# A change to a kernel

A Trainium2 kernel in Tile. Each change is traced through the code before it is run; then its result is given, and at the end why.

## The inputs

From the reference program:

~~~python
D_MODEL = 2048
BATCH = 1
SEQ = 256
DEPTH = 1
DEC_BATCH = 8
DEC_SEQ = 8
PAST_LEN = 2048
PAGE_SIZE = 128
D_CONV = D_MODEL // 2
D_SSM = D_MODEL - D_CONV
CONV_WIDTH = 31
SSM_GROUP_CH = 16
N_SSM_GROUPS = D_SSM // SSM_GROUP_CH
SSM_STATE = 64
D_FF = ((8 * D_MODEL // 3 + 255) // 256) * 256
D_IN = 2 * D_CONV + D_SSM
EPS = 1e-6
DT_MIN = 1e-3
DT_MAX = 1e-1
kernel_name = "hymba_conformer_conv_s5_decode_step"
_first_inputs = setup_inputs
_narrow_inputs = setup_inputs
~~~

The reference program's inputs, by name, type and shape:

~~~text
x_prompt: float32 [1, 256, 2048]
x_sample: float32 [8, 8, 2048]
state_conv: float32 [1, 8, 30, 1024]
state_ssm_re: float32 [1, 8, 64, 64]
state_ssm_im: float32 [1, 8, 64, 64]
norm_mix: float32 [1, 2048]
w_in: float32 [1, 2048, 3072]
conv_w: float32 [1, 31, 1024]
conv_b: float32 [1, 1024]
conv_ln_g: float32 [1, 1024]
conv_ln_b: float32 [1, 1024]
ssm_A_re: float32 [1, 64, 64]
ssm_A_im: float32 [1, 64, 64]
ssm_log_dt: float32 [1, 64]
ssm_B_re: float32 [1, 64, 64, 16]
ssm_B_im: float32 [1, 64, 64, 16]
ssm_C_re: float32 [1, 64, 16, 64]
ssm_C_im: float32 [1, 64, 16, 64]
ssm_D: float32 [1, 1024]
w_glu: float32 [1, 1024, 1024]
gnorm_conv: float32 [1, 1024]
gnorm_ssm: float32 [1, 1024]
w_out: float32 [1, 2048, 2048]
norm_ffn: float32 [1, 2048]
w_ffn_gate: float32 [1, 2048, 5632]
w_ffn_up: float32 [1, 2048, 5632]
w_ffn_down: float32 [1, 5632, 2048]
norm_final: float32 [2048]
~~~

## The kernel

This version passes the check below. Parts that the changes do not touch are left out, as marked.

~~~python
import math
from contextlib import ExitStack, contextmanager
import concourse.bass as bass
import concourse.tile as tile
from concourse import mybir
from concourse._compat import with_exitstack
F32 = mybir.dt.float32
F32R = mybir.dt.float32r
I32 = mybir.dt.int32
AF = mybir.ActivationFunctionType
OP = mybir.AluOpType
PSUM = bass.MemoryType.PSUM
DRAM = bass.MemoryType.DRAM
NTOK = 320
EPS = 1e-6
MAGIC = 12582912.0
BASE = 1000000
ORDER = (("s", 0), ("s", 1), ("c", 0), ("c", 1), ("c", 2), ("c", 3))
S0, S1 = (8 * ORDER.index(("s", i)) + 8 for i in range(2))
E_AT = {3: ("bbe", 1024), 6: ("convy", 0), 7: ("convy", 1024)}
PT_BUFS = 2
N_CBLK = 1
P_POST = 32
PLAN = ([(w, b, 3 + b, 4 + 1.2 * i + d) for i, b in enumerate((0, 1, 3, 6, 7))
         for w, d in (("v", 0), ("pre", 0.6))]
        + [x for b in range(4) for x in (("e", b, S0, S0 + 2 + b),)
           + ((("v", (2, 4, 5)[b], S0, S0 + 2 + b), ("pre", (2, 4, 5)[b], S0, S0 + 2.6 + b))
              if b < 3 else ())]
        + [("scan", 0, S0, S0 + 6)]
        + [("w", b, S0, S0 + 4 + b) for b in range(2)]
        + [("e", b, S1, S1 + 2 + b - 4) for b in range(4, 8)]
        + [("scan", 1, S1, S1 + 6)]
        + [x for b in range(8) for x in (("post", b, S1, P_POST + 1.5 * b),)
           + ((("w", b + 2, S1, P_POST - 2 + 1.5 * b),) if b < 6 else ())])
J_LN = 13
P_RMIX = 0.58
S_COPY = 65
P_LN = 62
SEQ = ("glu", "ssm", "conv")
P_GELU = 29
P_STATES = 4.37
S_CONV = [24, 24, 32, 32, 40, 40, 48, 48]
A_CONV = [25, 26, 33, 34, 41, 42, 49, 50]
P_CONV = [29, 31, 38, 40, 50, 53, 57, 60]
DMA_AHEAD = 9
RAW_BUFS = 4
ET = 2
VW = 2
N_UBUF = 2
UW = 656
PREP_AHEAD = 2
@with_exitstack
def kernel_body(ctx: ExitStack, tc: tile.TileContext,
                       x_prompt, x_sample, state_conv, state_ssm_re, state_ssm_im,
                       norm_mix, w_in, conv_w, conv_b, conv_ln_g, conv_ln_b,
                       ssm_A_re, ssm_A_im, ssm_log_dt, ssm_B_re, ssm_B_im, ssm_C_re, ssm_C_im,
                       ssm_D, w_glu, gnorm_conv, gnorm_ssm, w_out, norm_ffn, w_ffn_gate,
                       w_ffn_up, w_ffn_down, norm_final,
                       y_prompt, y_sample, ncv_p, nre_p, nim_p, ncv_s, nre_s, nim_s):
    nc = tc.nc
    V, A, G, T, SP = nc.vector, nc.scalar, nc.gpsimd, nc.tensor, nc.sync
    SLOT = 1000
    @contextmanager
    def when(slot):
        old = tc.cur_priority
        tc.cur_priority = int(BASE + slot * SLOT)
        yield
        tc.cur_priority = old
    const = ctx.enter_context(tc.tile_pool(name="const", bufs=1))
    rawp = ctx.enter_context(tc.tile_pool(name="rawp", bufs=RAW_BUFS))
    hlp = ctx.enter_context(tc.tile_pool(name="hlp", bufs=3))
    bigp = ctx.enter_context(tc.tile_pool(name="bigp", bufs=1))
    tmp = ctx.enter_context(tc.tile_pool(name="tmp", bufs=4))
    dram = ctx.enter_context(tc.tile_pool(name="dram", bufs=1, space=DRAM))
    psm = ctx.enter_context(tc.tile_pool(name="psm", bufs=5, space=PSUM))
    pss = ctx.enter_context(tc.tile_pool(name="pss", bufs=2, space=PSUM))
    def mm_tile():
        return psm.tile([128, NTOK], F32, tag="mm", name="mm")
    def sx_tile(shape):
        return pss.tile(shape, F32, tag="sx", name="sx")
    def cx_tile(shape):
        return pss.tile(shape, F32, tag="cx", name="cx", bufs=1)
    class Group:
        def __init__(self, srcs, nk, rhs, done):
            self.srcs, self.nk, self.rhs, self.done = srcs, nk, rhs, done
# ... lines 86 to 89 left out
    def add_group(*a, **kw):
        g = Group(*a, **kw)
        groups.append(g)
        for k0 in range(0, g.nk, 2):
            subs.append((g, k0))
    def emit_dma(i):
        g, k0 = subs[i]
        r = rawp.tile([128, 2, 512], F32, tag="raw", name="raw")
        for w, row0, col0, n, off in g.srcs:
            SP.dma_start(r[:, :, off:off + n],
                         w[row0 + k0 * 128:row0 + (k0 + 2) * 128, col0:col0 + n]
                         .rearrange("(k p) n -> p k n", p=128))
        raws[i] = r
    def emit_prep(i):
        g, k0 = subs[i]
        src = raws.pop(i)
        hi = hlp.tile([128, 2, 512], F32R, tag="hi", name="hi")
        lo = hlp.tile([128, 2, 512], F32R, tag="lo", name="lo")
        A.activation(hi, src, AF.Copy)
        V.tensor_tensor(lo, src, hi.bitcast(F32), op=OP.subtract)
        hls[i] = (hi, lo)
# ... lines 111 to 135 left out
    ident = const.tile([128, 128], F32, name="ident")
    ii = tmp.tile([128, 128], I32, tag="t", name="ii")
    G.iota(ii, pattern=[[1, 128]], base=0, channel_multiplier=-1)
    V.tensor_scalar(ident, ii, 0.0, None, op0=OP.is_equal)
    dmask = const.tile([128, 16], F32, name="dmask")
    im = tmp.tile([128, 16], I32, tag="t", name="im")
    G.iota(im, pattern=[[-1, 16]], base=0, channel_multiplier=1)
    V.tensor_scalar(dmask, im, 112.0, None, op0=OP.is_equal)
    ones1k = const.tile([128, 128], F32, name="ones1k")
    V.memset(ones1k, 1.0 / 1024.0)
    big = bigp.tile([128, 2, 16, NTOK], F32R, tag="big40", name="xhl")
    xh, xl = big[:, 0], big[:, 1]
    xTd = dram.tile([128, 16, NTOK], F32, name="xTd")
    tok = [(0, 128, x_prompt[0, 0:128, :]), (128, 128, x_prompt[0, 128:256, :]),
           (256, 64, x_sample.rearrange("b t d -> (b t) d"))]
    def r_tile(name):
        return const.tile([128, NTOK], F32, name=name, tag="R", bufs=2)
# ... lines 153 to 155 left out
    PV = const.tile([128, 72], F32, name="PV")
    convw = const.tile([128, 8, 32], F32, name="convw")
    G.memset(convw[:, :, 31:32], 0.0)
    def pv(i):
        return PV[:, i:i + 1]
    NMIX, NFFN, CB, LNG, LNB, GNC, GNS = 0, 16, 32, 40, 48, 56, 64
    cpool = ctx.enter_context(ExitStack())
    convp = cpool.enter_context(tc.tile_pool(name="convp", bufs=1))
    spool = ctx.enter_context(ExitStack())
    s5 = spool.enter_context(tc.tile_pool(name="s5", bufs=1))
    convy = convp.tile([128, 8, NTOK], F32, name="convy")
    def sm_tile(shape, name):
        return s5.tile(shape, F32, name=name, tag="sm", bufs=4)
    late = {}
    pvn = tmp.tile([56, 128], F32, tag="t", name="pvn")
    dummy = const.tile([1, 2], F32, name="dummy")
# ... lines 172 to 174 left out
    xearly = bigp.tile([128, 3, 1536], F32, tag="h20", name="xearly")
# ... lines 176 to 179 left out
    def load_x(cb):
        c0, n = xcols[cb]
        if c0 < 1536:
            t = xearly.rearrange("p b c -> p (b c)")[:, 3 * c0:3 * (c0 + n)]
        else:
            t = convp.tile([128, 1536], F32, name="xb", tag="wide")
        t = t.rearrange("p (j c) -> p j c", j=3)
        SP.dma_start(t[:, 0:2, :], xpv[:, :, c0:c0 + n])
        SP.dma_start(t[:64, 2, :], xsv[:, c0:c0 + n])
        xview[cb] = t
    nmn = tmp.tile([16, 128], F32, tag="t", name="nmn")
    def load_params():
        r0 = 0
        for src, n in pv_rows[1:]:
            SP.dma_start(pvn[r0:r0 + n], src.rearrange("l (r c) -> (l r) c", c=128))
            r0 += n
        late["cwn"] = s5.tile([128, 1024], F32, tag="ww", name="cwn", bufs=VW)
        SP.dma_start(late["cwn"][:31], conv_w[0])
    ssq = const.tile([128, 3, 5], F32, name="ssq")
    V.memset(ssq, 1.0)
    warm = sx_tile([128, 128])
    def x_block(cb):
        c0, w = xcols[cb]
        t = xview[cb]
        for kk in range(w // 128):
            k = c0 // 128 + kk
            with when(k / 2 - 2):
                ps = (cx_tile if k % 3 == 2 else sx_tile)([128, NTOK])
                for j, (t0, n, _) in enumerate(tok):
                    T.transpose(ps[:, t0:t0 + n], t[:n, j, kk * 128:(kk + 1) * 128], ident[:n, :n])
                if k == 0:
                    p = sx_tile([128, 16])
                    T.transpose(p, nmn, ident[:16, :16])
                    V.tensor_copy(PV[:, 0:16], p)
                A.activation(xh[:, k, :], ps, AF.Copy, scale=pv(NMIX + k))
                V.scalar_tensor_tensor(xl[:, k, :], ps, pv(NMIX + k), xh[:, k, :].bitcast(F32),
                                       op0=OP.mult, op1=OP.subtract)
                xr = convy[:, k % 8, :]
                nc.any.tensor_copy(xr, ps)
            with when(k):
                SP.dma_start(xTd[:, k, :], xr)
        with when(2):
            for j, (t0, n, _) in enumerate(tok):
                scr = s5.tile([128, 512], F32, name="sqx", tag="t2", bufs=1)
                A.activation(scr[:n, :w], t[:n, j, :], AF.Square, accum_out=ssq[:n, j, cb:cb + 1])
    def channel_vectors():
        with when(13):
            p = sx_tile([128, 56])
            T.transpose(p, pvn, ident[:56, :56])
            V.tensor_copy(PV[:, 16:72], p)
            for h in range(2):
                ps = sx_tile([128, 4, 31])
                for c in range(4):
                    T.transpose(ps[:, c, :], late["cwn"][:31, (4 * h + c) * 128:(4 * h + c + 1) * 128],
                                ident[:31, :31])
                V.tensor_copy(convw[:, 4 * h:4 * h + 4, 0:31], ps)
    def newton_rsqrt(dst, v, t):
        V.tensor_scalar(dst.bitcast(I32), v.bitcast(I32), -0.5, 1597463007.0,
                        op0=OP.mult, op1=OP.add)
        for _ in range(4):
            V.tensor_tensor(t, dst, dst, op=OP.mult)
            V.scalar_tensor_tensor(t, t, -0.5, v, op0=OP.mult, op1=OP.mult)
            V.scalar_tensor_tensor(dst, t, 1.5, dst, op0=OP.add, op1=OP.mult)
    def rstd_bcast(dst, v):
        g, t = (tmp.tile([128, 3], F32, name=n, tag="rt", bufs=4) for n in ("rg", "rt"))
        newton_rsqrt(g, v, t)
        ps = sx_tile([128, NTOK])
        for j, (t0, n, _) in enumerate(tok):
            T.matmul(ps[:, t0:t0 + n], g[:n, j:j + 1].to_broadcast([n, 128]), ident[:n, :n],
                     start=True, stop=True)
        V.tensor_copy(dst, ps)
    def token_mean(src, n_ch):
        ps = sx_tile([128, 3])
        for j, (t0, n, _) in enumerate(tok):
            T.matmul(ps[:n, j:j + 1], src[:, t0:t0 + n], ones1k[:, 0:1], start=True, stop=True)
        v = tmp.tile([128, 3], F32, name="rv", tag="rt", bufs=4)
        V.memset(v[64:128, 2:3], 1.0)
        V.tensor_scalar(v[:, 0:2], ps[:, 0:2], 1024.0 / n_ch, EPS, op0=OP.mult, op1=OP.add)
        V.tensor_scalar(v[:64, 2:3], ps[:64, 2:3], 1024.0 / n_ch, EPS, op0=OP.mult, op1=OP.add)
        return v
    def x_rstd():
        v = tmp.tile([128, 3], F32, name="rv", tag="rt", bufs=4)
        V.reduce_sum(v, ssq, axis=mybir.AxisListType.X)
        V.tensor_scalar(v, v, 1.0 / 2048.0, EPS, op0=OP.mult, op1=OP.add)
        rstd_bcast(Rmix, v)
    ubufs = [convp.tile([128, UW], F32, name=f"ubuf{i}") for i in range(N_UBUF)]
# ... lines 266 to 268 left out
    ysum = convp.tile([128, NTOK], F32, name="ysum")
    sc_dram = state_conv[0].rearrange("b t c -> (b t) c")
    us_ = {}
    tapw = convp.tile([128, 8, 4, 8], F32, name="tapw")
    tapd = dram.tile([1024, 32], F32, name="tapd")
    blkmask = const.tile([128, 32], F32, name="blkmask")
    def conv_taps():
        bi = tmp.tile([128, 32], I32, tag="t", name="bi")
        G.iota(bi, pattern=[[-4, 32]], base=0, channel_multiplier=1)
        bf = tmp.tile([128, 32], F32, tag="t", name="bf")
        V.tensor_copy(bf, bi)
        V.scalar_tensor_tensor(bf, bf, -3.0, bf, op0=OP.add, op1=OP.mult)
        V.tensor_scalar(blkmask, bf, 0.0, None, op0=OP.is_le)
        SP.dma_start(tapd.rearrange("(n p) k -> p n k", p=128), convw)
        SP.dma_start(tapw, bass.AP(tensor=tapd.tensor, offset=tapd.offset,
                                   ap=[[8, 128], [4096, 8], [1024, 4], [1, 8]]))
    cw_ = {}
    def conv_weights(c):
        w = convp.tile([128, 4, 8, 32], F32, name="cw", bufs=1)
        V.tensor_tensor(w, tapw[:, c, :, :, None].to_broadcast([128, 4, 8, 32]),
                        blkmask[:, None, None, :].to_broadcast([128, 4, 8, 32]), op=OP.mult)
        cw_[c] = w
    def conv_chunk(c):
        u = us_.pop(c)
        traced.add(("conv", c))
        stn = convp.tile([120, 2, 128], F32, name="stn", bufs=1)
        SP.dma_start(stn, sc_dram[:, c * 128:(c + 1) * 128]
                     .rearrange("(h r) c -> r h c", h=2))
        win_ = u[:, 350:654].rearrange("p (b t) -> p b t", t=38)
        A.activation(win_[:, :, 30:38], u[:, 286:350].rearrange("p (b t) -> p b t", t=8), AF.Copy)
        pc = sx_tile([128, 368])
        ps = pc[:, 0:240].rearrange("p (h r) -> p h r", h=2)
        for h in range(2):
            T.transpose(ps[:, h, :], stn[:, h, :], ident[:120, :120])
        A.activation(win_[:, :, 0:30], ps.rearrange("p h (b t) -> p (h b) t", t=30), AF.Copy)
        ps = pc[:94, 240:368]
        T.transpose(ps, u[:, 256:350], ident)
        uo = convp.tile([94, 128], F32, name="uo", bufs=1)
        A.activation(uo, ps, AF.Copy)
        SP.dma_start(ncv_p[0, 0, :, c * 128:(c + 1) * 128], uo[0:30])
        SP.dma_start(ncv_s[0, :, 22:30, c * 128:(c + 1) * 128], uo[30:94])
        ub = convp.tile([128, 4, UW - 24], F32, name="ub", tag="wide")
        for b in range(4):
            SP.dma_start(ub[:, b, :],
                         bass.AP(tensor=u.tensor, offset=u[32 * b:32 * b + 32].offset,
                                 ap=[[u.ap[0][0], 32], [8, 4], [1, UW - 24]]))
        cw = cw_.pop(c)
        with when(P_CONV[c]):
            acc = cx_tile([128, NTOK])
            for k in range(8):
                for b in range(4):
                    T.matmul(acc[32 * b:32 * b + 32, 0:256], cw[:, b, k, :], ub[:, b, k:k + 256],
                             start=(k == 0), stop=False, skip_group_check=True)
            for k in range(8):
                for b in range(4):
                    T.matmul(acc[32 * b:32 * b + 32, 256:320].rearrange("p (b t) -> p b t", t=8),
                             cw[:, b, k, :],
                             bass.AP(tensor=ub.tensor, offset=ub[:, b, 350 + k:351 + k].offset,
                                     ap=[list(ub.ap[0]), [38, 8], [1, 8]]),
                             start=False, stop=(k == 7), skip_group_check=True)
            A.activation(convy[:, c, :], acc, AF.Identity, bias=pv(CB + c))
        if c == 0:
            V.tensor_copy(ysum, convy[:, 0, :])
        else:
            V.tensor_tensor(ysum, ysum, convy[:, c, :], op=OP.add)
    us = bigp.tile([128, 5248], F32, tag="h20", name="us")
    uall = us[:, 0:2624].rearrange("p (g j) -> p g j", g=64)
    S = us[:, 2624:5248].rearrange("p (r q j) -> p r q j", r=2, q=32)
    st0 = S[:, :, :, 33:41]
    ud = dram.tile([8, 8, 128, 41], F32, name="ud")
    yd = dram.tile([1024, NTOK], F32, name="yd")
    KTd = dram.tile([8, 15, 16, 128], F32, name="KTd")
    pw = s5.tile([128, 9, 2, 32], F32, name="pw")
    CT = s5.tile([128, 2, 32, 16], F32, name="CT")
    Sn = s5.tile([128, 2, 32, 8], F32, name="Sn")
    hbd = s5.tile([128, 4, 2, 2, 41], F32, name="hbd")
    s_in = s5.tile([128, 4, 8, 41], F32, name="s_in")
    APr = s5.tile([128, 6, 32], F32, name="APr")
    APi = s5.tile([128, 6, 2, 32], F32, name="APi")
    Cblk = [s5.tile([128, 4, 2, 2, 16], F32, name=f"cblk{i}") for i in range(N_CBLK)]
    def cmul(eng, outr, outi, ar, ai, br, bi, t1, t2):
        eng.tensor_tensor(outr, ar, br, op=OP.mult)
        eng.tensor_tensor(t1, ai, bi, op=OP.mult)
        eng.tensor_tensor(outi, ar, bi, op=OP.mult)
        eng.tensor_tensor(t2, ai, br, op=OP.mult)
        eng.tensor_tensor(outr, outr, t1, op=OP.subtract)
        eng.tensor_tensor(outi, outi, t2, op=OP.add)
    def vexp(out, v, t, p_, ki):
        V.tensor_scalar(v, v, -87.0, 88.0, op0=OP.max, op1=OP.min)
        V.tensor_scalar(t, v, 1.4426950408889634, MAGIC, op0=OP.mult, op1=OP.add)
        V.tensor_scalar(t, t, MAGIC, None, op0=OP.subtract)
        V.scalar_tensor_tensor(v, t, -0.693359375, v, op0=OP.mult, op1=OP.add)
        V.scalar_tensor_tensor(v, t, 2.12194440e-4, v, op0=OP.mult, op1=OP.add)
        V.tensor_scalar(ki, t, 127.0, 8388608.0, op0=OP.add, op1=OP.mult)
        V.tensor_scalar(p_, v, 1.0 / 40320.0, None, op0=OP.mult)
        for c in (1.0 / 5040, 1.0 / 720, 1.0 / 120, 1.0 / 24, 1.0 / 6, 0.5, 1.0):
            V.scalar_tensor_tensor(p_, p_, c, v, op0=OP.add, op1=OP.mult)
        V.scalar_tensor_tensor(out, p_, 1.0, ki.bitcast(F32), op0=OP.add, op1=OP.mult)
    an = [sm_tile([32, 128], f"an{i}") for i in range(2)]
    ld = s5.tile([32, 2], F32, name="ld")
    def s5_load():
        SP.dma_start(an[0], ssm_A_re[0].rearrange("(q g) p -> q (g p)", g=2))
        SP.dma_start(an[1], ssm_A_im[0].rearrange("(q g) p -> q (g p)", g=2))
        SP.dma_start(ld, ssm_log_dt[0].rearrange("(q g) -> q g", g=2))
    def s5_load2():
        braw = s5.tile([128, 2, 32, 16], F32, tag="et", name="braw", bufs=ET)
        cn = [s5.tile([128, 8, 64], F32, name=f"cn{i}", tag="et", bufs=ET) for i in range(2)]
# ... lines 376 to 379 left out
        stn = [[sm_tile([128, 128], f"ssn{r}{h}") for h in range(2)] for r in range(2)]
        for r, src in enumerate((state_ssm_re, state_ssm_im)):
            for h in range(2):
                SP.dma_start(stn[r][h], src[0].rearrange("b (q g) p -> b q (g p)", g=2)
# ... lines 384 to 387 left out
    def s5_params():
        dtn = sm_tile([32, 128], "dtn")
        V.tensor_copy(dtn.rearrange("q (g p) -> q g p", g=2),
                      ld[:, :, None].to_broadcast([32, 2, 64]))
        ps = sx_tile([128, 3, 32])
        for i in range(3):
            T.transpose(ps[:, i, :], dtn if i == 2 else an[i], ident[:32, :32])
        prm = s5.tile([128, 1024], F32, name="prm", tag="vw", bufs=VW)
        P = s5p["P"] = prm[:, 0:512].rearrange("p (i q) -> p i q", q=32)
# ... lines 397 to 417 left out
        r2, z2, s2 = P[:, 10:12, :], P[:, 12:14, :], P[:, 14:16, :]
        V.scalar_tensor_tensor(r2[:, 0, :], th, -1.0, th, op0=OP.mult, op1=OP.max)
        V.tensor_scalar(r2[:, 0, :], r2[:, 0, :], -1.0, math.pi / 2, op0=OP.mult, op1=OP.add)
        V.tensor_copy(r2[:, 1, :], th)
# ... lines 422 to 431 left out
        t1, t2 = P[:, 13, :], P[:, 14, :]
# ... lines 433 to 443 left out
        V.tensor_tensor(t2, nr, Ai, op=OP.mult)
        V.tensor_tensor(kim, kim, t2, op=OP.subtract)
# ... lines 446 to 450 left out
        for lo_, n, by in ((4, 2, 6), (0, 4, 4)):
# ... lines 452 to 456 left out
        q8 = s5.tile([128, 6, 2, 32], F32, name="q8", tag="pt1", bufs=PT_BUFS)
        V.tensor_copy(q8[:, 0], pw[:, 0])
        cmul(V, q8[:, 1, 0], q8[:, 1, 1], pw[:, 0, 0], pw[:, 0, 1], pw[:, 0, 0], pw[:, 0, 1],
             w1[:, 0, 0], w1[:, 1, 0])
        b0 = q8[:, 1, 0][:, None, :].to_broadcast([128, 2, 32])
        b1 = q8[:, 1, 1][:, None, :].to_broadcast([128, 2, 32])
        cmul(V, q8[:, 2:4, 0], q8[:, 2:4, 1], q8[:, 0:2, 0], q8[:, 0:2, 1], b0, b1,
             w1[:, 0, :2], w1[:, 1, :2])
        for i in (4, 5):
            p = q8[:, i - 1]
            cmul(V, q8[:, i, 0], q8[:, i, 1], p[:, 0], p[:, 1], p[:, 0], p[:, 1],
                 w1[:, 0, 0], w1[:, 1, 0])
        V.tensor_copy(APr, q8[:, :, 0])
        V.tensor_scalar(APi[:, :, 0], q8[:, :, 1], -1.0, None, op0=OP.mult)
        V.tensor_copy(APi[:, :, 1], q8[:, :, 1])
    def s5_params2():
        kr, kim = s5p["P"][:, 10, :], s5p["P"][:, 11, :]
        z = sm_tile([112, 128], "zr")
        G.memset(z, 0.0)
        for c in Cblk:
            G.memset(c, 0.0)
        G.memset(s_in[:, :, :, 32:33], 0.0)
        G.memset(S[:, :, :, 0:1], 0.0)
        G.memset(hbd, 0.0)
        for b in range(8):
            SP.dma_start(KTd[b, 8:15], z)
        braw, cn, stn = s5_load2()
        krb = kr[:, :, None].to_broadcast([128, 32, 16])
        kib = kim[:, :, None].to_broadcast([128, 32, 16])
        tb = s5.tile([128, 2, 512], F32, name="tb", tag="vw", bufs=VW)
        late["bbe"] = convp.tile([128, 2048], F32, name="bbe", tag="wide")
        Bb = late["Bb"] = late["bbe"][:, 0:1024].rearrange("p (r q c) -> p r q c", r=2, q=32)
        tb0 = tb[:, 0].rearrange("p (q c) -> p q c", q=32)
        tb1 = tb[:, 1].rearrange("p (q c) -> p q c", q=32)
        cmul(V, Bb[:, 0], Bb[:, 1], krb, kib, braw[:, 0], braw[:, 1], tb0, tb1)
        up = s5.tile([64, 2, 32, 16], F32, name="up", tag="ww", bufs=VW)
        for r in range(2):
            for h in range(2):
                ps = sx_tile([64, 4, 128])
                for k in range(4):
                    T.transpose(ps[:, k, :], cn[r][:, 4 * h + k, :], ident)
                for g2, dst in enumerate((CT[:64], up)):
                    A.activation(dst[:, r, 16 * h:16 * h + 16, :]
                                 .rearrange("p (k q) c -> p k q c", k=4),
                                 ps.rearrange("p k (q g c) -> p k q g c", q=4, g=2)[:, :, :, g2, :],
                                 AF.Copy, scale=-1.0 if r else 1.0)
        SP.dma_start(CT[64:128], up)
        for r in range(2):
            ps = sx_tile([128, 2, 128])
            for h in range(2):
                T.transpose(ps[:, h, :], stn[r][h], ident)
            A.activation(st0[:, r].rearrange("p (h q) b -> p h b q", h=2),
                         ps.rearrange("p h (b q) -> p h b q", b=8), AF.Copy)
    Vt, Et, Wt = {}, {}, {}
    def cmul_block(e, o, x, y, shape, op0, op1):
        t = [s5.tile(shape, F32, name="pt1", tag="pt1", bufs=PT_BUFS) for _ in range(2)]
        e.tensor_tensor(o[:, :, 0], x(0), y(0), op=OP.mult)
        e.tensor_tensor(t[0], x(1), y(1), op=OP.mult)
        e.tensor_tensor(o[:, :, 1], x(0), y(1), op=OP.mult)
        e.tensor_tensor(o[:, :, 0], o[:, :, 0], t[0], op=op0)
        e.tensor_tensor(t[1], x(1), y(0), op=OP.mult)
        e.tensor_tensor(o[:, :, 1], o[:, :, 1], t[1], op=op1)
    def pool_v(b):
        v = s5.tile([128, 4, 2, 8, 16], F32, name="vw", tag="vw", bufs=VW)
        Vt[b] = v
        qs, Bb = slice(4 * b, 4 * b + 4), late["Bb"]
        def pb(r):
            return pw[:, 1:9, r, qs].rearrange("p s q -> p q s")[:, :, :, None].to_broadcast([128, 4, 8, 16])
        def bb(r):
            return Bb[:, r, qs, :][:, :, None, :].to_broadcast([128, 4, 8, 16])
        cmul_block(V, v, pb, bb, [128, 4, 8, 16], OP.subtract, OP.add)
    def pool_w(b):
        w = s5.tile([128, 4, 2, 8, 16], F32, name="ww", tag="ww", bufs=VW)
        Wt[b] = w
        qs = slice(4 * b, 4 * b + 4)
        def pb(r):
            return pw[:, 0:8, r, qs].rearrange("p s q -> p q s")[:, :, :, None].to_broadcast([128, 4, 8, 16])
        def cb(r):
            return CT[:, r, qs, :][:, :, None, :].to_broadcast([128, 4, 8, 16])
        cmul_block(V, w, pb, cb, [128, 4, 8, 16], OP.add, OP.subtract)
    def s5_cblk(b):
        cb = Cblk[b % N_CBLK]
        qs = slice(4 * b, 4 * b + 4)
        for g2 in range(2):
            sl = slice(64 * g2, 64 * g2 + 64)
            A.activation(cb[sl, :, :, g2, :], CT[sl, :, qs, :].rearrange("p r q c -> p q r c"), AF.Copy)
    def s5_pre(b):
        v = Vt[b]
        if b in E_AT:
            o, n = E_AT[b]
            e = (convy.rearrange("p c n -> p (c n)") if o == "convy" else late["bbe"])
            e = e[:, n:n + 1024].rearrange("p (q r n) -> p q r n", q=4, r=2)
        else:
            e = s5.tile([128, 4, 2, 128], F32, name="et", tag="et", bufs=ET)
        Et[b] = e
        for h in range(2):
            ps = sx_tile([128, 4, 128])
            for i in range(4):
                T.transpose(ps[:, i, :], v[:, 2 * h + i // 2, i % 2].rearrange("p s c -> p (s c)"), ident)
            A.activation(e[:, 2 * h:2 * h + 2].rearrange("p q r n -> p (q r) n"), ps, AF.Copy)
        cb = Cblk[b % N_CBLK]
        ps = sx_tile([128, 128])
        for q in range(4):
            for r in range(2):
                T.matmul(ps[32 * q:32 * q + 32, :], cb[:, q, r].rearrange("p g c -> p (g c)"),
                         v[:, q, r].rearrange("p s c -> p (s c)"), start=(r == 0), stop=(r == 1))
        ks = sm_tile([128, 128], "ks")
        A.activation(ks, ps, AF.Copy)
        kt_out(b, ks)
    def s_in_evac(b, ps):
        s = s_in[:, b % 4]
        traced.add(("u", b))
        for j0, n, t0 in ((0, 32, 0), (33, 8, 256)):
            V.tensor_tensor(s[:, :, j0:j0 + n].rearrange("p s j -> p j s"),
                            ps[:, t0:t0 + 8 * n].rearrange("p (j s) -> p j s", s=8),
                            Rmix[:, t0:t0 + 8 * n].rearrange("p (j s) -> p j s", s=8), op=OP.mult)
        if b % 4 < 3:
            return
        o = ud[b - 3:b + 1].rearrange("m s (c g) j -> g c (m s) j", g=8)
        for g in range(8):
            SP.dma_start(o[g], s_in[16 * g:16 * g + 16].rearrange("c m s j -> c (m s) j"))
        for m in range(b - 3, b + 1):
            SP.dma_start(uall[:, 8 * m:8 * m + 8, :].rearrange("p g j -> p (g j)"),
                         ud[m].rearrange("s (c g) j -> (s c) (g j)", g=8))
    def s5_e(b):
        e = Et.pop(b)
        assert ("u", b) in traced
        traced.add(("e", b))
        ps = sx_tile([128, 4, 2, 41])
        for q in range(4):
            for g2 in range(2):
                for r in range(2):
# ... lines 589 to 594 left out
    def scan_step(*parts):
        ws = [s5.tile([128, 2, *dst.shape[1:]], F32, name="scw", tag="scw", bufs=2)
              for dst, src, ar, ai in parts]
        for w, (dst, src, ar, ai) in zip(ws, parts):
            V.tensor_tensor(w[:, 0], src, ar, op=OP.mult)
            V.tensor_tensor(w[:, 1], src[:, ::-1], ai, op=OP.mult)
        for i in range(2):
            for w, (dst, src, ar, ai) in zip(ws, parts):
                V.tensor_tensor(dst, dst, w[:, i], op=OP.add)
    def powers(i, h, n):
        qs = slice(8 * h, 8 * h + 8)
        return (APr[:, i, None, qs, None].to_broadcast([128, 2, 8, n]),
                APi[:, i, :, qs, None].to_broadcast([128, 2, 8, n]))
    def s5_scan(h):
        assert all(("e", b) in traced for b in range(4 * h, 4 * h + 4))
        traced.add(("scan", h))
        Ps = [(k, S[:, :, 8 * k:8 * k + 8, 1:33].rearrange("p r q (b i) -> p r q b i", i=4))
              for k in (2 * h, 2 * h + 1)]
# ... lines 613 to 618 left out
        for i in range(3):
            scan_step(*((P[:, :, :, 1:8, i], P[:, :, :, 0:7, 3], *powers(i, k, 7)) for k, P in Ps))
    def s5_sample_states():
        assert all(("e", b) in traced for b in range(8))
        for h in range(2):
            scan_step(*((Sn[:, :, 8 * k:8 * k + 8], st0[:, :, 8 * k:8 * k + 8], *powers(0, k, 8))
                        for k in (2 * h, 2 * h + 1)))
    def s5_states():
        assert ("scan", 0) in traced and ("scan", 1) in traced
        for r, dst in enumerate((nre_p, nim_p)):
            ps = sx_tile([32, 128])
            T.transpose(ps, S[:, r, :, 32], ident)
            o = sm_tile([32, 128], "so32")
            A.activation(o, ps, AF.Copy)
            SP.dma_start(dst[0, 0].rearrange("(q g) p -> q (g p)", g=2), o)
        for r, dst in enumerate((nre_s, nim_s)):
            for h in range(2):
                sg = sm_tile([128, 8, 16], "stg")
                A.activation(sg, Sn[:, r, 16 * h:16 * h + 16, :].rearrange("p q b -> p b q"), AF.Copy)
                ps = sx_tile([128, 128])
                T.transpose(ps, sg.rearrange("p b q -> p (b q)"), ident)
                o = sm_tile([128, 128], "so128")
                A.activation(o, ps, AF.Copy)
                SP.dma_start(dst[0].rearrange("b (q g) p -> b q (g p)", g=2)
                             [:, 16 * h:16 * h + 16, :], o)
    Tt = {}
    def kt_out(b, ks):
        dbc = sm_tile([128, 128], "dbc")
        SP.dma_start(dbc, bass.AP(tensor=ssm_D.tensor, offset=ssm_D.offset + 128 * b,
                                  ap=[[0, 128], [1, 128]]))
        dm = sm_tile([128, 8, 16], "dm")
        V.tensor_tensor(dm, dbc.rearrange("p (g c) -> p g c", g=8),
                        dmask[:, None, :].to_broadcast([128, 8, 16]), op=OP.mult)
        ps = sx_tile([128, 128])
        T.transpose(ps, ks, ident)
        kt = sm_tile([128, 128], "kt")
        V.tensor_tensor(kt, ps, dm.rearrange("p g c -> p (g c)"), op=OP.add)
        SP.dma_start(KTd[b, 0:8], kt)
    def make_t(b):
        ts_ = s5.tile([128, 8, 8, 16], F32, name="tst")
        SP.dma_start(ts_, bass.AP(tensor=KTd.tensor, offset=KTd.offset + b * 15 * 2048,
                                  ap=[[128, 128], [2048, 8], [1, 128]]))
        t2 = s5.tile([128, 8, 8, 16], F32, name="t2", tag="t2", bufs=1)
        A.activation(t2, ts_.rearrange("p t g c -> p g t c"), AF.Copy)
        Tt[b] = t2
    def s5_hbd(b):
        for g2 in range(2):
            sl = slice(64 * g2, 64 * g2 + 64)
            A.activation(hbd[sl, :, :, g2, :], S[sl, :, 4 * b:4 * b + 4, :]
                         .rearrange("p r q j -> p q r j"), AF.Copy)
    def s5_post(b):
        w = Wt.pop(b)
        assert ("scan", b // 4) in traced
        t2 = Tt.pop(b)
        ps = sx_tile([128, 8, 41])
        for q in range(4):
            for r in range(2):
                T.matmul(ps[:, 2 * q:2 * q + 2, :].rearrange("p g j -> p (g j)"),
                         w[:, q, r].rearrange("p t c -> p (t c)"),
                         hbd[:, q, r].rearrange("p g j -> p (g j)"),
                         start=(q == 0 and r == 0), stop=False, skip_group_check=True)
        for g in range(8):
            T.matmul(ps[:, g, :], t2[:, g].rearrange("p t c -> p (t c)"),
                     uall[:, 8 * b + g, :], start=False, stop=(g == 7),
                     skip_group_check=True)
        y5 = s5.tile([128, 8, 40], F32, name="y5", bufs=2)
        A.activation(y5[:, :, 0:32], ps[:, :, 0:32], AF.Copy)
        A.activation(y5[:, :, 32:40], ps[:, :, 33:41], AF.Copy)
        SP.dma_start(yd[128 * b:128 * b + 128], y5.rearrange("p g j -> p (g j)"))
    def open_g():
        spool.close()
        gst = cpool.enter_context(ExitStack())
        gp = gst.enter_context(tc.tile_pool(name="gp", bufs=1))
        late["gp"] = gp
        late["ge"] = gp.tile([128, 8, NTOK], F32, name="ge")
        late[halves[1]] = gp.tile([128, 2, 8, NTOK], F32R, name="half2")
    def open_mid():
        mid = bigp.tile([128, 2, 2, 8, NTOK], F32R, tag="big40", name="mid")
        late["gehl"], late[halves[0]] = mid[:, 0], mid[:, 1]
    def sums(name, n=2):
        t = convp.tile([128, n, NTOK], F32, name=name, tag="wide")
        return [t[:, i] for i in range(n)]
    C0 = 2.0 * math.sqrt(2.0 / math.pi)
    def gelu(b):
        gp = late["gp"]
        ge, gehl = late["ge"], late["gehl"]
        if b % 4 == 0:
            yls = late["yl"] = gp.tile([128, 32, 40], F32, name="yl", bufs=2)
            for g in range(8):
                SP.dma_start(yls[16 * g:16 * g + 16],
                             bass.AP(tensor=yd.tensor, offset=yd.offset + b * 128 * NTOK + 40 * g,
                                     ap=[[NTOK, 16], [16 * NTOK, 32], [1, 40]]))
        yl = late["yl"][:, 8 * (b % 4):8 * (b % 4) + 8]
        sq = gp.tile([128, 8, 40], F32, name="gsq", bufs=3)
        A.activation(sq, yl, AF.Square)
        A.activation(sq, sq, AF.Copy, bias=C0, scale=C0 * 0.044715)
        z = gp.tile([128, 8, 40], F32, name="gz", bufs=3)
        V.tensor_tensor(z, sq, yl, op=OP.mult)
        A.activation(z, z, AF.Sigmoid)
        gv = ge[:, b, :].rearrange("p (j t) -> p t j", t=8)[:, ::-1, :]
        V.tensor_tensor(gv, z, yl, op=OP.mult)
        A.activation(gehl[:, 0, b, :], ge[:, b, :], AF.Copy)
        V.tensor_tensor(gehl[:, 1, b, :], ge[:, b, :], gehl[:, 0, b, :].bitcast(F32), op=OP.subtract)
    def ssm_out(m, ps):
        gp = late["gp"]
        if m == 0:
            late["ssum"] = late["gp"].tile([128, NTOK], F32, name="ssum")
        ge, sm, ssum = late["ge"], late["ssm"], late["ssum"]
        sg = tmp.tile([128, NTOK], F32, tag="t", name="sg")
        A.activation(sg, ps, AF.Sigmoid)
        V.tensor_tensor(sg, sg, ge[:, m, :], op=OP.mult)
        sq = tmp.tile([128, NTOK], F32, tag="t", name="sq")
        A.activation(sq, sg, AF.Square)
        if m == 0:
            V.tensor_copy(ssum, sq)
        else:
            V.tensor_tensor(ssum, ssum, sq, op=OP.add)
        A.activation(sm[:, 0, m, :], sg, AF.Copy, scale=pv(GNS + m))
        V.scalar_tensor_tensor(sm[:, 1, m, :], sg, pv(GNS + m), sm[:, 0, m, :].bitcast(F32),
                               op0=OP.mult, op1=OP.subtract)
    def rms(src, n, dst):
        rstd_bcast(dst, token_mean(src, n))
    ln = {}
    def ln_mean():
        assert ("conv", 7) in traced
        t = sums("lnt", 8)
        ln["t"], ln["s"] = t[:4], t[4:]
        ps = sx_tile([128, NTOK])
        T.matmul(ps, ones1k, ysum, start=True, stop=True)
        A.activation(ln["t"][0], ps, AF.Copy)
    def ln_square(c):
        mu, _, vs, _ = ln["t"]
        V.tensor_tensor(convy[:, c], convy[:, c], mu, op=OP.subtract)
        sq = ln["s"][c % 4]
        A.activation(sq, convy[:, c], AF.Square)
        if c == 0:
            V.tensor_copy(vs, sq)
        else:
            V.tensor_tensor(vs, vs, sq, op=OP.add)
    def ln_rstd():
        _, rl, vs, _ = ln["t"]
        rms(vs, 1024, rl)
    def ln_apply(c):
        _, rl, _, csum = ln["t"]
        cv = late["conv"]
        sg = ln["s"][c % 4]
        V.tensor_tensor(convy[:, c], convy[:, c], rl, op=OP.mult)
        A.activation(sg, convy[:, c], AF.Silu, bias=pv(LNB + c), scale=pv(LNG + c))
        A.activation(cv[:, 0, c, :], sg, AF.Copy, scale=pv(GNC + c))
        V.scalar_tensor_tensor(cv[:, 1, c, :], sg, pv(GNC + c), cv[:, 0, c, :].bitcast(F32),
                               op0=OP.mult, op1=OP.subtract)
        A.activation(sg, sg, AF.Square)
        if c == 0:
            V.tensor_copy(csum, sg)
        else:
            V.tensor_tensor(csum, csum, sg, op=OP.add)
    def ln_end():
        late["Rc"] = r_tile("Rc")
        rms(ln["t"][3], 1024, late["Rc"])
    def proj_rhs(k):
        return xh[:, k, :], xl[:, k, :]
    win = w_in[0]
    def c_done(i):
        vals = {}
        def f(m, ps):
            if m < 2:
                vt = tmp.tile([128, NTOK], F32, tag="t", name="vt")
# ... lines 786 to 789 left out
            gt = tmp.tile([128, NTOK], F32, tag="t", name="gt")
# ... lines 791 to 797 left out
    def s_done(i):
        def f(m, ps):
            s_in_evac(4 * i + m, ps)
        return f
    for kind, i in ORDER:
        if kind == "c":
            add_group([(win, 0, 256 * i, 256, 0), (win, 0, 1024 + 256 * i, 256, 256)], 16,
                      proj_rhs, c_done(i))
        else:
            add_group([(win, 0, 2048 + 512 * i, 512, 0)], 16, proj_rhs, s_done(i))
    n_proj = len(subs)
    def rhs(name):
        return lambda k: (late[name][:, 0, k, :], late[name][:, 1, k, :])
    wo = w_out[0]
    starts = {}
    def open_h():
        h = bigp.tile([128, 16, NTOK], F32, tag="h20", name="h")
        late["h"] = h
        for k in range(0, 16, 4):
            SP.dma_start(h[:, k:k + 4, :], xTd[:, k:k + 4, :])
    def m1_done(i, R):
        def f(m, ps):
            n = 4 * i + m
            h = late["h"]
            t = tmp.tile([128, NTOK], F32, tag="t", name="t")
            V.tensor_tensor(t, ps, late[R], op=OP.mult)
            V.tensor_tensor(h[:, n, :], h[:, n, :], t, op=OP.add)
        return f
    def open_hn():
        late["hn"] = bigp.tile([128, 2, 16, NTOK], F32R, tag="big40", name="hn")
    def m2_done(i, R):
        def f(m, ps):
# ... lines 830 to 832 left out
            t = tmp.tile([128, NTOK], F32, tag="t", name="t")
# ... lines 834 to 838 left out
            sq = tmp.tile([128, NTOK], F32, tag="t", name="sq")
            A.activation(sq, h[:, n, :], AF.Square)
            if n == 0:
                V.tensor_copy(hsum, sq)
            else:
                V.tensor_tensor(hsum, hsum, sq, op=OP.add)
        return f
    halves = [x for x in SEQ if x != "glu"]
    for part in SEQ:
        starts[part] = len(subs)
        for i in range(2 if part == "glu" else 4):
            if part == "glu":
                add_group([(w_glu[0], 0, 512 * i, 512, 0)], 8, rhs("gehl"),
                          lambda m, ps, i=i: ssm_out(4 * i + m, ps))
                continue
            done = (m1_done, m2_done)[halves.index(part)]
            if part == "ssm":
                add_group([(wo, 1024, 512 * i, 512, 0)], 8, rhs("ssm"), done(i, "Rs"))
            else:
                add_group([(wo, 0, 512 * i, 512, 0)], 8, rhs("conv"), done(i, "Rc"))
    n_last = starts[halves[1]]
    n_m2 = len(subs)
    parts = [3, 3, 3, 2]
    first = [0, 3, 6, 9]
    aout = {}
    def open_f():
        cpool.close()
        fst = ctx.enter_context(ExitStack())
        fp = fst.enter_context(tc.tile_pool(name="fp", bufs=1))
        late["fp"] = fp
    def gate_done(p_, i):
        def f(m, ps):
            fp = late["fp"]
            if p_ not in aout:
                aout[p_] = fp.tile([128, 2, 12, NTOK], F32R, name="aout", bufs=2)
            t = fp.tile([128, NTOK], F32, name="fg", bufs=6)
            V.tensor_tensor(t, ps, late["Rf"], op=OP.mult)
            A.activation(t, t, AF.Silu)
            late["sg", p_, i, m] = t
        return f
    def up_done(p_, i):
        def f(m, ps):
            fp = late["fp"]
            a = aout[p_]
            k = 4 * i + m
            t = late.pop(("sg", p_, i, m))
            u = fp.tile([128, NTOK], F32, name="fu", bufs=3)
            V.tensor_tensor(u, ps, late["Rf"], op=OP.mult)
            V.tensor_tensor(u, u, t, op=OP.mult)
            A.activation(a[:, 0, k, :], u, AF.Copy)
            V.tensor_tensor(a[:, 1, k, :], u, a[:, 0, k, :].bitcast(F32), op=OP.subtract)
        return f
    wg, wu, wd = w_ffn_gate[0], w_ffn_up[0], w_ffn_down[0]
    def hn_rhs(k):
        return late["hn"][:, 0, k, :], late["hn"][:, 1, k, :]
    def add_gu(p_):
        for i in range(parts[p_]):
            c0 = 512 * (first[p_] + i)
            add_group([(wg, 0, c0, 512, 0)], 16, hn_rhs, gate_done(p_, i))
            add_group([(wu, 0, c0, 512, 0)], 16, hn_rhs, up_done(p_, i))
    def down_done(p_, i):
        def f(m, ps):
            n = 4 * i + m
            h = late["h"]
            V.tensor_tensor(h[:, n, :], ps, h[:, n, :], op=OP.add)
            if p_ == 3:
                tail_chunk(n)
        return f
    def add_d(p_):
        for i in range(4):
            add_group([(wd, 512 * first[p_], 512 * i, 512, 0)], 4 * parts[p_],
                      lambda k: (aout[p_][:, 0, k, :], aout[p_][:, 1, k, :]), down_done(p_, i))
    add_gu(0)
    add_gu(1)
# ... lines 913 to 919 left out
    def open_tail():
        fp = late["fp"]
        yt = bigp.tile([128, 4, 2048], F32, tag="big40", name="yt")
        late["Y"], late["nf"] = yt[:, 0:3], yt[:, 3]
        late["fsum"] = fp.tile([128, NTOK], F32, name="fsum")
        SP.dma_start(late["nf"], bass.AP(tensor=norm_final.tensor, offset=norm_final.offset,
                                         ap=[[0, 128], [1, 2048]]))
    def tail_chunk(n):
        h, Y, nf, fsum = late["h"], late["Y"], late["nf"], late["fsum"]
        sq = tmp.tile([128, NTOK], F32, tag="t", name="sq")
# ... lines 930 to 932 left out
        elif n < 15:
            V.tensor_tensor(fsum, fsum, sq, op=OP.add)
        else:
            V.tensor_tensor(fsum, fsum, sq, op=OP.add)
        ps = sx_tile([128, 3, 128])
        for j, (t0, w, _) in enumerate(tok):
            T.transpose(ps[:w, j, :], h[:, n, t0:t0 + w], ident)
        cs = slice(n * 128, n * 128 + 128)
# ... lines 941 to 943 left out
    def tail_end():
# ... lines 945 to 948 left out
        r, t = (tmp.tile([128, 3], F32, name=n, tag="rt", bufs=4) for n in ("rg", "rt"))
        newton_rsqrt(r, v, t)
        for i in range(6):
            j, c = i // 2, slice(i % 2 * 1024, i % 2 * 1024 + 1024)
            w = tok[j][1]
            if i % 2:
                A.activation(Y[:w, j, c], Y[:w, j, c], AF.Copy, scale=r[:w, j:j + 1])
            else:
                V.tensor_scalar(Y[:w, j, c], Y[:w, j, c], r[:w, j:j + 1], None, op0=OP.mult)
            SP.dma_start(outs[j][:, c], Y[:w, j, c])
# ... lines 959 to 971 left out
    with when(-1.5):
        load_x(4)
    x_block(0)
    x_block(1)
    with when(3):
        s5_params()
    x_block(2)
    x_block(3)
    x_block(4)
    with when(P_RMIX):
        x_rstd()
    with when(4):
        s5_params2()
        load_params()
    channel_vectors()
    with when(14):
        conv_taps()
    jobs = {}
    def c_step(c):
        return c
    def job(slot, fn, *a, prio=None):
        jobs.setdefault(slot, []).append((slot if prio is None else prio, fn, a))
    def pre(b):
        s5_cblk(b)
        s5_pre(b)
    def post(b):
        make_t(b)
        s5_hbd(b)
        s5_post(b)
    job(n_proj, open_mid)
    parts_ = dict(v=pool_v, pre=pre, e=s5_e, w=pool_w, scan=s5_scan, post=post)
    for what, b, slot, prio in PLAN:
        job(min(slot, starts["glu"]), parts_[what], b, prio=prio)
    at = max(n_proj, S1 + 9)
    job(S1 + 6, s5_sample_states, prio=S1 + P_STATES)
    job(S1 + 10, s5_states, prio=S1 + P_STATES)
    job(at, open_g)
    for b in range(8):
        job(at, gelu, b, prio=S1 + P_GELU + b / 2)
    for b in range(8):
        job(S_CONV[b], conv_weights, b, prio=A_CONV[b] - 4)
        job(S_CONV[b], conv_chunk, b, prio=A_CONV[b])
    job(S_COPY, lambda: SP.dma_start(ncv_s[0, :, 0:22, :], state_conv[0, :, 8:30, :]))
    at = S_CONV[7] + 1 if SEQ[0] == "conv" else n_proj + J_LN
    job(at, ln_mean, prio=P_LN)
    for c in range(8):
        job(at, ln_square, c, prio=P_LN)
    job(at, ln_rstd, prio=P_LN)
    for c in range(8):
        job(at, ln_apply, c, prio=P_LN)
    job(at, ln_end, prio=P_LN)
    job(starts[halves[0]], open_h)
    def open_ssm():
        late["Rs"] = r_tile("Rs")
        rms(late["ssum"], 1024, late["Rs"])
    job(starts["ssm"], open_ssm, prio=starts["ssm"] - 2)
    for i in range(n_m2):
        for prio, fn, a in jobs.pop(i, []):
            with when(prio):
                fn(*a)
        if i == n_last:
            open_hn()
            late["mu_sum"], = sums("hsum", 1)
        run_slot(i)
    assert not jobs
    with when(n_m2 - 2):
        late["Rf"] = r_tile("Rf")
        rms(late["mu_sum"], 2048, late["Rf"])
    open_f()
    for i in range(n_m2, len(subs)):
        if i == n_d3:
            with when(i):
                open_tail()
        run_slot(i)
    with when(len(subs)):
        tail_end()
_INS = ['x_prompt', 'x_sample', 'state_conv', 'state_ssm_re', 'state_ssm_im', 'norm_mix', 'w_in',
# ... lines 1049 to 1051 left out
_OUTS = [(1, 256, 2048), (8, 8, 2048), (1, 1, 30, 1024), (1, 1, 64, 64), (1, 1, 64, 64),
         (1, 8, 30, 1024), (1, 8, 64, 64), (1, 8, 64, 64)]
def kernel(**inputs):
# ... lines 1055 to 1061 left out
    for name in _INS:
        a = _np.ascontiguousarray(inputs[name])
        arrays[f"in_{name}_dram"] = a
        args.append(nc.dram_tensor(f"in_{name}_dram", a.shape, _mybir.dt.from_np(a.dtype), kind="ExternalInput").ap())
    for i, shape in enumerate(_OUTS):
        args.append(nc.dram_tensor(f"out_{i}_dram", shape, _mybir.dt.float32, kind="ExternalOutput").ap())
# ... lines 1068 to 1072 left out
~~~

## The check

Each version is built for the chip and then run in the instruction-level simulator with its race detector on. The run must end, and the outputs must be finite and agree with the reference within bounds. A version can fail by a data race, a semaphore race, a deadlock, NaN or inf, wrong values, a read of memory that it has not written, or a refusal by the build. The simulator fills memory that was never written with NaN and refuses most reads of bytes that still belong to an earlier tile. Tile gives a tile its slot at its first write; tiles of one tag take their slots in the order in which the code first writes them, while other ready work may be reordered; a deadlock over slots is found when the kernel is built.

## Change 1, to the kernel above

~~~diff
--- before.py
+++ after.py
@@ -17,15 +17,13 @@
 BASE = 1000000
 ORDER = (("s", 0), ("s", 1), ("c", 0), ("c", 1), ("c", 2), ("c", 3))
 S0, S1 = (8 * ORDER.index(("s", i)) + 8 for i in range(2))
-E_AT = {3: ("bbe", 1024), 6: ("convy", 0), 7: ("convy", 1024)}
+E_AT = {2: 0, 3: 1024}
 PT_BUFS = 2
 N_CBLK = 1
 P_POST = 32
-PLAN = ([(w, b, 3 + b, 4 + 1.2 * i + d) for i, b in enumerate((0, 1, 3, 6, 7))
-         for w, d in (("v", 0), ("pre", 0.6))]
-        + [x for b in range(4) for x in (("e", b, S0, S0 + 2 + b),)
-           + ((("v", (2, 4, 5)[b], S0, S0 + 2 + b), ("pre", (2, 4, 5)[b], S0, S0 + 2.6 + b))
-              if b < 3 else ())]
+PLAN = ([(w, b, 3 + b, 4 + 1.4 * b + d) for b in range(4) for w, d in (("v", 0), ("pre", 0.7))]
+        + [x for b in range(4) for x in (("e", b, S0, S0 + 2 + b), ("v", b + 4, S0, S0 + 2 + b),
+                                         ("pre", b + 4, S0, S0 + 2.7 + b))]
         + [("scan", 0, S0, S0 + 6)]
         + [("w", b, S0, S0 + 4 + b) for b in range(2)]
         + [("e", b, S1, S1 + 2 + b - 4) for b in range(4, 8)]
@@ -41,7 +39,7 @@
 P_STATES = 4.37
 S_CONV = [24, 24, 32, 32, 40, 40, 48, 48]
 A_CONV = [25, 26, 33, 34, 41, 42, 49, 50]
-P_CONV = [29, 31, 38, 40, 50, 53, 57, 60]
+P_CONV = [27, 30, 35, 38, 43, 46, 51, 54]
 DMA_AHEAD = 9
 RAW_BUFS = 4
 ET = 2
@@ -484,8 +482,7 @@
         krb = kr[:, :, None].to_broadcast([128, 32, 16])
         kib = kim[:, :, None].to_broadcast([128, 32, 16])
         tb = s5.tile([128, 2, 512], F32, name="tb", tag="vw", bufs=VW)
-        late["bbe"] = convp.tile([128, 2048], F32, name="bbe", tag="wide")
-        Bb = late["Bb"] = late["bbe"][:, 0:1024].rearrange("p (r q c) -> p r q c", r=2, q=32)
+        Bb = late["Bb"] = s5.tile([128, 2, 32, 16], F32, name="Bb", tag="tst", bufs=1)
         tb0 = tb[:, 0].rearrange("p (q c) -> p q c", q=32)
         tb1 = tb[:, 1].rearrange("p (q c) -> p q c", q=32)
         cmul(V, Bb[:, 0], Bb[:, 1], krb, kib, braw[:, 0], braw[:, 1], tb0, tb1)
@@ -543,19 +540,20 @@
     def s5_pre(b):
         v = Vt[b]
         if b in E_AT:
-            o, n = E_AT[b]
-            e = (convy.rearrange("p c n -> p (c n)") if o == "convy" else late["bbe"])
-            e = e[:, n:n + 1024].rearrange("p (q r n) -> p q r n", q=4, r=2)
+            n = E_AT[b]
+            e = convy.rearrange("p c n -> p (c n)")[:, n:n + 1024]
+            e = e.rearrange("p (q r n) -> p q r n", q=4, r=2)
         else:
             e = s5.tile([128, 4, 2, 128], F32, name="et", tag="et", bufs=ET)
         Et[b] = e
+        pt_ = sx_tile if b < 4 else cx_tile
         for h in range(2):
-            ps = sx_tile([128, 4, 128])
+            ps = pt_([128, 4, 128])
             for i in range(4):
                 T.transpose(ps[:, i, :], v[:, 2 * h + i // 2, i % 2].rearrange("p s c -> p (s c)"), ident)
             A.activation(e[:, 2 * h:2 * h + 2].rearrange("p q r n -> p (q r) n"), ps, AF.Copy)
         cb = Cblk[b % N_CBLK]
-        ps = sx_tile([128, 128])
+        ps = pt_([128, 128])
         for q in range(4):
             for r in range(2):
                 T.matmul(ps[32 * q:32 * q + 32, :], cb[:, q, r].rearrange("p g c -> p (g c)"),
@@ -655,7 +653,7 @@
         V.tensor_tensor(kt, ps, dm.rearrange("p g c -> p (g c)"), op=OP.add)
         SP.dma_start(KTd[b, 0:8], kt)
     def make_t(b):
-        ts_ = s5.tile([128, 8, 8, 16], F32, name="tst")
+        ts_ = s5.tile([128, 8, 8, 16], F32, name="tst", tag="tst", bufs=1)
         SP.dma_start(ts_, bass.AP(tensor=KTd.tensor, offset=KTd.offset + b * 15 * 2048,
                                   ap=[[128, 128], [2048, 8], [1, 128]]))
         t2 = s5.tile([128, 8, 8, 16], F32, name="t2", tag="t2", bufs=1)
~~~

### Trace

1. The diff, hunk by hunk.
   - `E_AT` becomes `{2: 0, 3: 1024}`: E tiles 2 and 3 now live in `convy`; 6 and 7 lose their fixed homes.
   - `PLAN`: v/pre for b = 0..3 go to slots 3 to 6; v/pre for b = 4..7 go to slot S0, interleaved with e 0..3.
   - `P_CONV`: only priorities of the conv matmul blocks.
   - `s5_params2`: `Bb` moves from half of `bbe` (convp, tag "wide") to s5 tag "tst", one buffer.
   - `s5_pre`: E view offsets; PSUM tiles come from `sx_tile` for b < 4 and from `cx_tile` (tag "cx", bufs=1) for b >= 4.
   - `make_t`: `ts_` gets tag "tst", bufs=1, shared with `Bb`.

2. Slot numbers. `ORDER` puts "s",0 at index 0 and "s",1 at index 1, so S0 = 8 and S1 = 16. Each projection group has nk = 16 and so 8 subs. `for i in range(n_m2)` pops the jobs of slot i in list order before `run_slot(i)`. Slots 3, 4, 5, 6 trace v0 pre0, v1 pre1, v2 pre2, v3 pre3. Slot 8 traces e0, v4, pre4, e1, v5, pre5, e2, v6, pre6, e3, v7, pre7, then scan 0, w0, w1. Slot 16 traces e4, e5, e6, e7, and so on. The assert `("e", b) in traced` for scan 0 holds, since e0..e3 precede it.

3. Does `Bb` under "tst" have its bytes at the right times? `cmul(V, Bb[:, 0], Bb[:, 1], ...)` writes it in `s5_params2`, before any v. It is 2·32·16·4 = 4096 bytes, the same as the `ts_` tile of 8·8·16·4 bytes. Its last reader is `pool_v(7)` in slot 8, and the first `make_t` is in a post job of slot 16. The first `ts_` write waits for that release, and `pool_v(7)` needs nothing from a post. No added bytes arise, as `ts_` had a buffer before. Closed by the order v7 before post0.

4. Is the `convy` use for E 2 and 3 safe? `convy` flattened is 8·320 = 2560 floats per partition; [0:1024] and [1024:2048] lie inside it and are disjoint. `xr = convy[:, k % 8, :]` is stored to `xTd` during `x_block`, which is traced earlier, and Tile tracks the overlap. The conv chunks write `convy[:, c, :]` from slot 24, after e2 and e3 in slot 8. This closes for the printed lines.

5. Tag "vw", two buffers: prm, tb, v0, v1, ..., v7. v2 needs v0 free, whose readers are in pre0; v6 needs v4 free, whose readers are in pre4. prm is read through `s5p["P"]` in `s5_params2`, before any v. Nothing here reaches forward, provided pre4 and pre5 finish.

6. Tag "et", ET = 2 buffers. The order of first writes is braw, cn0, cn1, then E of every b not in `E_AT`: 0, 1, 4, 5, 6, 7. An E tile stays held until its reader `s5_e(b)`, which takes it by `e = Et.pop(b)`; the matmul lines there are partly left out, but no other consumer of E is printed.
   - E0 and E1 take the two buffers once braw and the cn tiles go.
   - E4 (in pre4) takes a buffer after e0, traced just before pre4.
   - E5 takes the other after e1, traced just before pre5.
   - E6 (in pre6) finds both buffers held by E4 and E5. The releases come from e4 and e5, which belong to slot 16.
   In the passing code the et sequence was 0, 1, 2, 4, 5: E2 after e0, E4 after e1, E5 after e2, and 6 and 7 sat in `convy`. Every release was traced before the write that needed it. That property is now gone for E6 and E7.

7. Question: can e4 simply be scheduled ahead of pre6's evacuation? Other ready work may be reordered, so a late trace position alone does not stop it. e4 needs E4, the u blocks 4..7 from `s_in_evac`, and its own PSUM tile `ps = sx_tile([128, 4, 2, 41])`. The u blocks come from group s1, subs 8..15, through the "mm", "raw", "hi" and "lo" tags and `s_in`; none of the printed lines there use "et". So the open point is the tag "sx".

8. Tag "sx" order. The new `pt_` sends pre6's two transpose tiles and its K tile to "cx", which takes them out of e4's way. pre6 ends with `kt_out(b, ks)`, however, and there stands, unchanged, `ps = sx_tile([128, 128])` followed by `T.transpose(ps, ks, ident)`. So in code order the sx writes of slot 8 include kt_out(6), then e3, then kt_out(7), and only in slot 16 comes e4's tile. First writes within one tag keep code order, so e4's sx tile may not be written before the sx tile of kt_out(6).

9. What does kt_out(6) wait for? It transposes `ks`, which `A.activation(ks, ps, AF.Copy)` fills from pre6's third cx tile. "cx" has one buffer: the third tile needs the second released, the second needs the first released, and the first is released only after `A.activation(e[:, 2 * h:2 * h + 2]..., ps, AF.Copy)`. That activation is the first write of E6, so it needs an "et" buffer.

10. The chain closes: E6 write -> needs e4 (or e5) done -> e4's (or e5's) sx tile -> behind kt_out(6)'s sx tile -> ks -> third cx tile -> first cx tile's evacuation -> E6 write. Taking e5 instead of e4 does not help, as its sx tile comes later still. Having two sx buffers does not help either, because the block is the order of first writes and not the count of free buffers. Priorities (pre6 at 12.7, e4 at 18) do not alter the tag order.

11. Remaining places. conv `acc` tiles are also "cx" and queue behind pre7, so they would starve as well. The "sm" tiles of pre6 (ks, dbc, dm, kt) hold four buffers at most and add nothing to the cycle. The `P_CONV` numbers only move priorities. Tag "wide" loses `bbe` and keeps xb, ub and the later sums, which is fewer holders than before.

12. Weighing: the `Bb` move, the `convy` views and the priorities close. The fault is a circular wait between tag "et" (two buffers for E4, E5, E6) and tag "sx" through `kt_out`. It depends on no timing, and no data ever reaches a value check. The forecast is that the build's slot allocation finds the deadlock.

Verdict before the run: it deadlocks (chance of passing: 4 in 100).

### Result

The version deadlocked.

~~~text
DeadlockException: Deadlock detected!
Tile stn_2449 (needed by I-2450, InstDMACopy from kernel.py::293) is waiting for a slot of tag 'stn' (without tag= or offset=, a tile's tag is its name) of pool 'convp' (bufs=1); all of that tag's slots are held by stn_2363.
Tile h_4289 (needed by I-4290, InstDMACopy from kernel.py::815) is waiting for a slot of tag 'h20' of pool 'bigp' (bufs=1); all of that tag's slots are held by us_120.
Tile ww_1834 (needed by I-1837, InstTensorTensor from kernel.py::510) is waiting for a slot of tag 'ww' (without tag= or offset=, a tile's tag is its name) of pool 's5' (bufs=2); all of that tag's slots are held by ww_1359, ww_1368.
Tile cx_1180 (needed by I-1181, InstMatmult from kernel.py::553) is waiting for a slot of tag 'cx' (without tag= or offset=, a tile's tag is its name) of pool 'pss' (bufs=1); all of that tag's slots are held by cx_1174.
Tile et_1173 (needed by I-1179, InstActivation from kernel.py::554) is waiting for a slot of tag 'et' (without tag= or offset=, a tile's tag is its name) of pool 's5' (bufs=2); all of that tag's slots are held by et_1047, et_1110.
Tile tst_1879 (needed by I-1880, InstDMACopy from kernel.py::657) is waiting for a slot of tag 'tst' (without tag= or offset=, a tile's tag is its name) of pool 's5' (bufs=1); all of that tag's slots are held by tst_1843.
Tile t2_1845 (needed by I-1846, InstActivation from kernel.py::660) is waiting for a slot of tag 't2' (without tag= or offset=, a tile's tag is its name) of pool 's5' (bufs=1); all of that tag's slots are held by t2_1809.
Tile cw_2447 (needed by I-2448, InstTensorTensor from kernel.py::286) is waiting for a slot of tag 'cw' (without tag= or offset=, a tile's tag is its name) of pool 'convp' (bufs=1); all of that tag's slots are held by cw_2361.
[cut]
~~~

## Trying a fix

Steps 6 and 10 found it: `et_1173` is E6, held out by `et_1047` and `et_1110`, E4 and E5; `cx_1180` waits behind `cx_1174` as step 9 says. The message is cut. E6 and E7 need homes freed by earlier-traced readers: the `convy` halves after e2 and e3.

~~~diff
--- before.py
+++ after.py
@@ -18,5 +18,5 @@
 ORDER = (("s", 0), ("s", 1), ("c", 0), ("c", 1), ("c", 2), ("c", 3))
 S0, S1 = (8 * ORDER.index(("s", i)) + 8 for i in range(2))
-E_AT = {2: 0, 3: 1024}
+E_AT = {2: 0, 3: 1024, 6: 0, 7: 1024}
 PT_BUFS = 2
 N_CBLK = 1
~~~

Tag "et" now serves only E0, E1, E4 and E5 after the loads, and e0 and e1 precede pre4 and pre5. E6 overwrites E2 after e2, E7 overwrites E3 after e3; both readers are traced earlier, so these waits point backward. No bytes are added. Conv chunks must wait for e6 and e7, as in the passing kernel. A second fault behind the first, in left-out lines, is the remaining risk, and it looks small. Chance of passing: 90 in 100.

The patched version passed the check.

The run confirms that giving E6 and E7 the `convy` halves removes the deadlock for the check; the patched version was not run on a chip. The patch cures the fault: it puts E6 and E7 back in `convy` and keeps the rest of the change. By their bytes, chunks 0 to 3 wait for e6 and chunks 3 to 6 for e7; chunk 7 starts at float 2240, past both homes, and waits through the one-buffer tag "cx", behind chunk 6. Moving pre6 after e4 and pre7 after e5, in slot 16, would be another way; e4 itself cannot move to slot 8, because `assert ("u", b) in traced` would fail there.

## Why change 1 failed

The rule is Tile's, as the check states it: a tile takes its slot at its first write, and first writes within one tag keep code order. A tag is therefore safe here when each release it needs is traced before the write that waits for it and is not itself held, through data or any other tag, behind that write. Before the change E6 and E7 lay in `convy`, one standing tile, so they asked "et" for no slot.

On a chip. The build stops while the instructions are being ordered, so no program exists and nothing reaches a chip.

The trace in hindsight. The forecast was right. Step 6 decided it, by listing the first writes against `ET = 2`; steps 8 to 10 closed the cycle through `kt_out` and the one-buffer "cx" tag.

The failing run shows the "et" wait and the "cx" wait behind it. The sx link of steps 8 and 10 remains likely, because no sx tile stands in the printed part of the message. The pass of the patched version bears out that the missing homes for E6 and E7 were the fault, and it shows no second deadlock behind it.

Steps 6 and 7 leaned on `s5_e`, whose lines are partly left out, and on `run_slot`, whose body is not printed.

To carry over. When a change moves producers earlier or takes away a tile's fixed home, list the first writes of the shared tag in code order and check that each reader freeing a slot is not itself held, through data or any tag such as a PSUM one, behind the write that waits for that slot.
